# A change to a kernel

A Trainium2 kernel in raw Bass. Each change is traced through the code before it is run; then its result is given, and at the end why.

## The inputs

From the reference program:

~~~python
D_MODEL = 1024
BATCH = 1
SEQ = 512
DEPTH = 1
N_MEM = 256
D_MIX = D_MODEL
D_HYENA = D_MIX // 2
HYENA_GROUPS = 8
HYENA_ORDER = 2
D_MLSTM = D_MIX - D_HYENA
MLSTM_HEADS = 4
MLSTM_HEAD_DIM = D_MLSTM // MLSTM_HEADS
MLSTM_CHUNK = 64
FILTER_BANDS = 16
FILTER_EMB = 1 + 2 * FILTER_BANDS
FILTER_HIDDEN = 64
FILTER_DIRS = 2
FILTER_CH = HYENA_ORDER * FILTER_DIRS * D_HYENA
FILTER_OUT_SCALE = 0.05
DECAY_TARGET = 1e-2
SHORT_DECAY_PCT = 0.3
LONG_DECAY_PCT = 1.5
XATTN_HEADS = 4
XATTN_HEAD_DIM = D_MODEL // XATTN_HEADS
D_FF = 4 * D_MODEL
EPS = 1e-6
HY_COLS = (HYENA_ORDER + 1) * D_HYENA
ML_QK_COLS = 2 * D_MLSTM
ML_GATE_COLS = 4 * MLSTM_HEADS
D_IN_PROJ = HY_COLS + ML_QK_COLS + 2 * D_MLSTM + ML_GATE_COLS
CHUNK = 64
CONV_WIDTH = D_MODEL
CONV_GROUPS = 16
CONV_K = 3
LRU_WIDTH = D_MODEL
LRU_HEADS = 16
LRU_HEAD_DIM = LRU_WIDTH // LRU_HEADS
LRU_CONV_K = 4
LRU_C = 8.0
D_FF_2 = ((-(-8 * D_MODEL // 3)) + 255) // 256 * 256
RMS_EPS = 1e-6
def setup_inputs(seed=0):
    out = dict(first_inputs(seed))
    for name, value in second_inputs(seed + 1).items():
        if name != "x":
            out[name + "_2"] = value
    return out
def setup_inputs(seed=0):
    import zlib
    import numpy as np
    out = dict(_drawn_inputs(seed))
    spreads = {}
    factors = {'hy_filt_freq1': 8.0,
     'hy_filt_freq2': 8.0,
     'hy_norm_g': 4.124,
     'ml_conv_b': 4.245,
     'ml_norm_g': 3.862,
     'norm_x_g': 8.0,
     'norm_mem_g': 8.0,
     'norm_ff_g': 2.793,
     'lru_ba_2': 24.096,
     'lru_bx_2': 8.0,
     'gate_bias_2': 8.0,
     'ln2_g_2': 4.804}
    for name, (base, spread) in spreads.items():
        noise = np.random.default_rng([zlib.crc32(name.encode()), seed]).standard_normal(out[name].shape)
        drawn = base * np.exp(spread * noise) if base else spread * noise
        out[name] = jnp.asarray(drawn.astype(out[name].dtype))
    for name, factor in factors.items():
        out[name] = (out[name] * factor).astype(out[name].dtype)
    return out
~~~

## The kernel

This version passes the check below. Parts that the changes do not touch are left out, as marked.

~~~python
import math
from contextlib import ExitStack
import numpy as np
import concourse.bass as bass
from concourse import mybir
F32 = mybir.dt.float32
F32R = mybir.dt.float32r
ALU = mybir.AluOpType
ACT = mybir.ActivationFunctionType
AX = mybir.AxisListType
P = 128
T = 512
TT = T // P
# ... lines 14 to 17 left out
EPS = 1e-6
RING = 4
STRIP = 8 * P
N_VO, N_SPEC, N_GATE, N_QK, N_Z, N_HY = 8, 3, 1, 8, 12, 4
# ... lines 22 to 24 left out
S_GATE = S_SPEC + N_SPEC
S_QK = S_GATE + N_GATE
S_Z = S_QK + N_QK
S_HY = S_Z + N_Z
# ... lines 29 to 37 left out
HY_STRIPS = ((S_HY + 1, S_HY + 5, S_HY + 6, S_HY + 7), tuple(range(S_HY + 12, S_HY + 16)))
# ... lines 39 to 54 left out
STEPS = 4 * 2 * TT
# ... lines 56 to 68 left out
NCOL = 304
assert _n <= NCOL
KB = 1024
# ... lines 72 to 76 left out
class Chain:
    def __init__(self, eng, sem):
        self.eng, self.sem, self.n, self.off = eng, sem, 0, 0
    def add(self, ins):
        ins.then_inc(self.sem, 1)
        self.n += 1
    def sync(self):
        self.eng.wait_ge(self.sem, self.off + self.n)
# ... lines 85 to 102 left out
def build(nc, A, out):
    ctx = ExitStack()
    with ctx:
        def at(name, cols, offset, dt=F32):
            return nc.alloc_sbuf_tensor_at("m_" + name, [P, cols], dt, offset=SBUF0 + offset)
        def sem(name):
            return ctx.enter_context(nc.semaphore(name))
# ... lines 110 to 113 left out
        XH = at("XH", KT * T, 64 * KB, F32R)
# ... lines 115 to 117 left out
        YM = at("YM", 4 * T, 32 * KB, F32R)
# ... lines 119 to 136 left out
        TM = at("TM", 16 * T, 96 * KB)
        VX = at("VX", 4 * TT * (P + 1), 128 * KB)
        QK = at("QK", 8 * T, 136 * KB + 128)
# ... lines 140 to 147 left out
        gX = at("gX", 2 * T, 112 * KB)
        gY = at("gY", 2 * T, 116 * KB)
        sel = at("sel", 4 * P, 192 * KB + 3584)
        sel_r = at("sel_r", 4 * P, 192 * KB + 3584, F32R)
        gMH = at("gMH", 2 * T, 112 * KB, F32R)
        gML = at("gML", 2 * T, 42 * KB, F32R)
        ZH = at("ZH", TT * T, 136 * KB + 128, F32R)
        ZL = at("ZL", TT * T, 144 * KB + 128, F32R)
        QH = at("QH", 8 * T, 120 * KB, F32R)
        QL = at("QL", 8 * T, 32 * KB, F32R)
        skip = at("skip", 2 * T, 120 * KB)
        qs = at("qs", 4 * T, 64 * KB)
        x_res = at("x_res", KT * T, 136 * KB + 128)
        ftmp = at("ftmp", 2 * T, 188 * KB + 128)
        memf = at("memf", KT * MEM, 56 * KB)
        mem_sq = at("mem_sq", KT * MEM, 48 * KB)
        NH = at("NH", KT * MEM, 48 * KB, F32R)
# ... lines 165 to 192 left out
        sums = at("sums", 16, small + 256 + (NCOL + 4 * P) * 4)
# ... lines 194 to 197 left out
        s0 = at("s0", T, small + 9760)
        s1 = at("s1", T, small + 11808)
        ex = [s0, s1, at("ex2", T, 116 * KB), at("ex3", T, 118 * KB)]
        acc = at("acc", T, small + 13856)
        coef = at("coef", 2 * P, small + 13856, F32R)
        misc = at("misc", 80, small + 15904)
        def col(name, k=0, rows=P):
            return const[0:rows, COL[name] + k:COL[name] + k + 1]
        def dcol(name, k):
            return const[:, bass.ds(k + COL[name], 1)]
        ps = ctx.enter_context(nc.psum_tensor("ps", [P, 8, T], F32))
        def tile(buf, k):
            return buf[:, k * T:(k + 1) * T]
# ... lines 211 to 219 left out
        def f(ap):
            return ap.bitcast(F32)
# ... lines 222 to 225 left out
        pe_done = sem("pe_done")
# ... lines 227 to 270 left out
        squared = sem("squared")
# ... lines 272 to 276 left out
        vo_kept = sem("vo_kept")
# ... lines 278 to 280 left out
        z_kept = sem("z_kept")
# ... lines 282 to 293 left out
        m_w = sem("m_w")
        m_out = sem("m_out")
        m_outused = sem("m_outused")
        m_o = sem("m_o")
        m_sums = sem("m_sums")
# ... lines 299 to 304 stand in the diff
        z_high = sem("z_high")
        z_ready = sem("z_ready")
        freq = sem("freq")
        q_sum = sem("q_sum")
        q_hi = sem("q_hi")
        p_ready = sem("p_ready")
        p_last = sem("p_last")
        sq_in = sem("sq_in")
        sq_out = sem("sq_out")
        mix_hi = sem("mix_hi")
        i_used = sem("i_used")
        i_even = sem("i_even")
# ... lines 317 to 352 left out
        def causal(n):
            d, j = n // TT % 2, n % TT
            return slice(0, (j + 1) * P) if d else slice(j * P, T)
        def weights(n, tt=None):
# ... lines 357 to 395 left out
        def _(pool):
            def low(slot):
                for part in range(2):
                    c = slice(slot * STRIP + part * (STRIP // 2), slot * STRIP + (part + 1) * (STRIP // 2))
                    nc.gpsimd.tensor_tensor(w_lo[:, c], raw[:, c], f(w_hi[:, c]), ALU.subtract).then_inc(lo_ready, 1)
            def lows(first, end):
                full, rest = divmod(end - first, RING)
                if full:
                    with pool.Fori(0, full) as i:
                        for u in range(RING):
                            pool.wait_ge(hi_ready, i * RING + (first + u + 1))
                            low((first + u) % RING)
                for n in range(end - rest, end):
                    pool.wait_ge(hi_ready, n + 1)
                    low(n % RING)
            def product_low(o, j):
                pool.wait_ge(q_hi, o * TT + j + 1)
                b = (j % 2) * 2
                nc.gpsimd.tensor_tensor(QL[:, 2 * j * T:(2 * j + 2) * T], qs[:, b * T:(b + 2) * T],
                                        f(QH[:, 2 * j * T:(2 * j + 2) * T]), ALU.subtract).then_inc(p_ready, 1)
            for part in range(2):
                pool.wait_ge(hi_first, part + 1)
                c = slice(part * T, (part + 1) * T)
                nc.gpsimd.tensor_tensor(w_lo[:, c], raw[:, c], f(w_hi[:, c]), ALU.subtract).then_inc(lo_ready, 1)
            lows(1, S_HY + 6)
            product_low(0, 0)
            lows(S_HY + 6, S_HY + 8)
            product_low(0, 1)
            product_low(0, 2)
            lows(S_HY + 8, S_HY + 16)
            product_low(1, 0)
            lows(S_HY + 16, S_HY + 17)
            product_low(1, 1)
            product_low(1, 2)
            lows(S_HY + 17, N_STRIPS)
        @block.tensor
        def _(pe):
            def three(dst, slot, k, xh, xl, first, last):
                c = slice(slot * STRIP + k * P, slot * STRIP + (k + 1) * P)
                pe.matmul(dst, w_hi[:, c], xh, start=first, stop=False)
# ... lines 436 to 458 left out
            def unit(q):
# ... lines 460 to 464 left out
                elif q == 1:
                    pe.wait_ge(c_inv, 1)
                elif q == 4:
# ... lines 468 to 525 left out
            for s in range(5):
# ... lines 527 to 533 left out
                for part in ((0, 1), (1, 0), (0, 1), (0, 1), (0,))[s]:
# ... lines 535 to 547 left out
                    if s == 0 and part == 0:
                        pe.wait_ge(vo_kept, N_VO)
                        pe.wait_ge(mem_sum, 1)
                        pe.matmul(ps[:, 4, 0:MEM], ones, s0[:, 0:MEM], start=True, stop=True).then_inc(norm_all, 1)
# ... lines 552 to 562 left out
            def z_turn(m):
                pe.wait_ge(z_conv, m + 1)
                if m:
                    pe.wait_ge(z_kept, m)
# ... lines 567 to 592 left out
            pe.wait_ge(qk_free, N_QK + 2)
# ... lines 594 to 603 left out
            def outputs(unit):
                hd, d = divmod(unit, 2)
                pe.wait_ge(m_w, TT * (unit + 1))
                if unit:
                    pe.wait_ge(m_outused, unit)
                else:
                    pe.wait_ge(g_colsv, 1)
                for tt in range(TT):
                    js = range(tt, TT) if d else range(tt + 1)
                    for j in js:
                        v = (hd * TT + j) * (P + 1)
                        mm = pe.matmul(ps[:, 6 + tt // 2, (tt % 2) * 256:(tt % 2) * 256 + P + 1],
                                       weights(unit * TT + j, tt), VX[:, v:v + P + 1],
                                       start=(j == js[0]), stop=(j == js[-1]))
                mm.then_inc(m_out, 1)
            row(0)
            pe.wait_ge(evac, E_Z)
            for n in range(STEPS):
# ... lines 622 to 624 left out
                pe.matmul(ps[:, n % 2, r], QK[:, (4 + hd) * T + j * P:(4 + hd) * T + (j + 1) * P],
                          QK[:, hd * T + r.start:hd * T + r.stop], start=True, stop=True).then_inc(m_qk, 1)
# ... lines 627 to 633 left out
            def back(first, count0, qs=range(4)):
                for q in qs:
                    b = 6 + q % 2
                    if q >= 2:
                        pe.wait_ge(mixed, count0 + q - 1)
                    for tt in range(TT):
                        c = (first + q) * T + tt * P
                        mm = pe.transpose(ps[:, b, tt * P:(tt + 1) * P], TM[:, c:c + P], ident)
                    mm.then_inc(y_back, 1)
            def keys(i):
                n = K_STRIPS[i]
                pe.wait_ge(lo_ready, (n + 1) * 2)
                if i == 1:
                    pe.wait_ge(z_kept, N_Z)
# ... lines 648 to 651 left out
                for k in range(KT):
                    c = slice(k * MEM, (k + 1) * MEM)
# ... lines 654 to 656 left out
            def values(i):
# ... lines 658 to 661 left out
                for mt in range(2):
                    for kk in range(2):
                        k = i % 4 * 2 + kk
                        a = slice(k * MEM + mt * P, k * MEM + (mt + 1) * P)
                        c = slice(n % RING * STRIP + kk * T, n % RING * STRIP + (kk + 1) * T)
# ... lines 667 to 670 left out
            def forward(o, j):
                n = HY_STRIPS[o][j // 2]
                pe.wait_ge(lo_ready, (n + 1) * 2)
                for part in range(2):
                    i = 2 * j + part
# ... lines 676 to 681 left out
                    half = (part + j // 2) % 2
                    for k in range(2):
                        mm = three(ps[:, b, :], n % RING, (j % 2) * 4 + part * 2 + k,
                                   tile(ZH, k * 2 + half), tile(ZL, k * 2 + half), k == 0, k == 1)
                    mm.then_inc(pe_done if part and j % 2 else freq, 1)
            def inverse(o, j):
                n = HY_STRIPS[o][2 + j // 2]
                pe.wait_ge(lo_ready, (n + 1) * 2)
                if j < TT - 1:
                    pe.wait_ge(p_ready, o * (TT - 1) + j + 1)
# ... lines 692 to 701 stand in the diff
                    for k in range(2):
                        mm = three(ps[:, 4 + half * 2 + k, :], n % RING, (j % 2) * 4 + part * 2 + k,
                                   tile(QH, 2 * j + part), tile(QL, 2 * j + part), j == 0, j == 3)
                if j % 2:
                    mm.then_inc(pe_done, 1)
            pe.wait_ge(evac, E_WOUT)
            pe.wait_ge(mem_ready, KT)
            keys(0)
            pe.wait_ge(z_ready, 2)
            pe.wait_ge(m_w, STEPS)
# ... lines 712 to 721 stand in the diff
            for j in range(TT):
                inverse(0, j)
            for i in range(4, KT):
                keys(i)
            pe.wait_ge(z_ready, 4)
            pe.wait_ge(kv_out, KT)
            for j in range(TT):
                forward(1, j)
            for j in range(TT):
# ... lines 731 to 736 stand in the diff
                               k == 4, k == 3)
                return mm
            for u in range(4):
                pe.wait_ge(lo_ready, (S_WOUT + u + 1) * 2)
                if u % 2 == 0:
# ... lines 742 to 748 stand in the diff
                mm = wout_part(0, (k,))
            mm.then_inc(pe_done, 1)
            for u in range(1, N_SQ):
                if u >= 4:
                    pe.wait_ge(lo_ready, (S_WOUT + u + 1) * 2)
# ... lines 754 to 757 left out
            def scores(hd):
                if hd == 0:
                    pe.wait_ge(evac, E_WQ + 2)
                elif hd == 1:
# ... lines 762 to 803 left out
            def ff_up(c, i):
                for u in range(4):
                    first = isinstance(c, int) and i == 0 and u == 0
# ... lines 807 to 822 left out
            def in_turn(i):
                for v in range(2):
                    mt = i * 2 + v
                    first = isinstance(mt, int) and mt == 0
# ... lines 827 to 874 left out
        def _(act):
            def high(n, slot, count):
                act.wait_ge(landed[slot], count * 16)
                c = slice(slot * STRIP, (slot + 1) * STRIP)
                act.activation(w_hi[:, c], raw[:, c], ACT.Copy).then_inc(hi_ready, 1)
            def ahead(n):
                m = n + 3
                if m < N_STRIPS:
                    high(m, m % RING, m // RING + 1)
# ... lines 884 to 886 left out
            def root(n, dst=rstd):
                act.wait_ge(norm_inv, n + 1)
                c = slice(0, MEM if n == 0 else T)
                act.activation(dst[:, c], s0[:, c], ACT.Sqrt).then_inc(norm_rstd, 1)
# ... lines 891 to 894 left out
            def tiles_out(r, s, e, gain, dh, first=0, second=None):
                for u in range(KT):
# ... lines 897 to 899 left out
                    if dh is not None:
                        act.activation(tile(dh, u), tile(h, u), ACT.Copy, scale=gain(u)).then_inc(x_high, 1)
                    if u >= 2:
                        act.wait_ge(summed, 8 * r + u - 1)
                    act.activation((s0, s1)[u % 2][:], tile(h, u), ACT.Square).then_inc(squared, 1)
                    if second is not None:
                        if u:
                            act.wait_ge(summed_two, u)
                        act.activation(e1[:], tile(h, u), ACT.Square, scale=second(u)).then_inc(squared_two, 1)
# ... lines 909 to 911 left out
            act.activation(misc[64:P, 72:73], hid[64:P, 0:1], ACT.Copy).then_inc(achain, 1)
            def x_highs(i):
                act.wait_ge(ld_x[i], 16)
                for k in (2 * i, 2 * i + 1):
                    act.activation(tile(XH, k), tile(x_in, k), ACT.Copy, scale=col("mix_g", k)).then_inc(f_xh, 1)
# ... lines 917 to 919 left out
            def unit_high(q):
                act.wait_ge(f_fold, q + 1)
                act.activation(tap_pair(0, q), (evens_, odds)[q % 2][q // 2 % 2][:], ACT.Copy).then_inc(f_hi, 1)
            act.wait_ge(landed[0], 16)
            for part in range(2):
                c = slice(part * T, (part + 1) * T)
                act.activation(w_hi[:, c], raw[:, c], ACT.Copy).then_inc(hi_first, 1)
# ... lines 927 to 950 left out
            act.activation(hneg[:, 1:T], hid[:, 1:T], ACT.Copy, scale=col("sgn")).then_inc(f_neg, 1)
            ahead(1)
            act.wait_ge(c_inv, 1)
            act.activation(misc[:, 76:80], misc[:, 72:76], ACT.Sqrt).then_inc(c_root, 1)
# ... lines 955 to 980 left out
            for tt in range(TT):
                act.activation(tokens(TM, 12 * T)[:, :, tt, :], heads(4 + tt), ACT.Sigmoid,
                               scale=misc[:, 76 + tt:77 + tt]).then_inc(vo_kept, 1)
            def spectrum(s):
                if s % 2 == 0:
                    ahead(S_SPEC + s // 2)
                if s == 0:
                    act.wait_ge(norm_all, 2)
                    for i in range(2):
                        act.activation(coef[0:1, i * P:(i + 1) * P], ones[0:1, :], ACT.Copy, scale=1.0 - 0.5 * i
# ... lines 991 to 995 left out
                for part in range(2 if s < 4 else 1):
                    for o in range(2):
                        dst = HB[:, o * T:(o + 1) * T] if s == 4 else tile((Hc, Hs)[part], o * TT + s)
                        ins = act.activation(dst, ps[:, (s % 2) * 4 + part * 2 + o, :], ACT.Copy)
                        if o == 1 and (part == 1 or s == 4):
                            ins.then_inc(spec_out, 1)
                        else:
                            ins.then_inc(achain, 1)
            def memory_highs(first, end):
                for k in range(first, end):
                    c = slice(k * MEM, (k + 1) * MEM)
                    act.wait_ge(mem_n, k + 1)
                    act.activation(NH[:, c], memf[:, c], ACT.Copy).then_inc(mem_high, 1)
            spectrum(0)
            act.wait_ge(norm_inv, 1)
            act.activation(s1[:, MEM:2 * MEM], s0[:, MEM:2 * MEM], ACT.Sqrt).then_inc(norm_rstd, 1)
            act.wait_ge(norm_inv, 2)
            act.activation(rstd[:], xs[:, T:2 * T], ACT.Sqrt).then_inc(norm_rstd, 1)
# ... lines 1014 to 1018 left out
            act.activation(misc[:, 8:16], misc[:, 0:8], ACT.Exp, scale=-1.0).then_inc(sp_exp, 1)
# ... lines 1020 to 1023 left out
            def silu(u):
                act.wait_ge(conv, u + 1)
                act.activation(tile(QK, u), cbuf[:, (u % 2) * T:(u % 2 + 1) * T], ACT.Silu).then_inc(qk_free, 1)
            ahead(S_GATE)
            act.wait_ge(g_abs, 1)
            act.activation(gX[0:4, :], gX[0:4, :], ACT.Exp, scale=-1.0).then_inc(g_exp, 1)
# ... lines 1030 to 1039 stand in the diff
                    act.activation(gMH[0:4, :], gM[0:4, :], ACT.Copy).then_inc(g_high, 1)
                    act.wait_ge(ld_sel, 16)
                    act.activation(sel_r[0:4, :], sel[0:4, :], ACT.Copy).then_inc(g_high, 1)
            def keep(m):
                act.wait_ge(z_turned, m + 1)
                act.activation(tile(TM, m), ps[:, 4, :], ACT.Copy).then_inc(z_kept, 1)
            def out_squares(hd):
                act.wait_ge(m_o, hd + 1)
                squared = tile(QK, hd) if hd < 3 else tile(qs, 0)
                for tt in range(TT):
                    c = slice((12 + hd) * T + tt * P, (12 + hd) * T + (tt + 1) * P)
                    act.activation(squared[:, tt * P:(tt + 1) * P], TM[:, c], ACT.Square,
                                   accum_out=sums[:, hd * TT + tt:hd * TT + tt + 1]).then_inc(m_sums, 1)
            ahead(S_Z)
            ahead(S_Z + 1)
            keep(0)
            ahead(S_Z + 2)
            def behind(n):
# ... lines 1058 to 1062 left out
                if n > 2 * TT and n % (2 * TT) == 7:
                    out_squares(n // (2 * TT) - 1)
            act.wait_ge(g_colsv, 1)
            for n in range(STEPS):
# ... lines 1067 to 1071 left out
                act.activation(ex[n % 4][:, causal(n)], ps[:, 5, causal(n)], ACT.Exp, bias=misc[:, c:c + 1]
                               ).then_inc(m_exp, 1)
                behind(n)
            for n in range(STEPS, STEPS + 4):
                behind(n)
            def z_highs(o, k):
                act.wait_ge(z_sum, 2 * o + k + 1)
                c = slice(2 * k * T, (2 * k + 2) * T)
                act.activation(ZH[:, c], qs[:, c], ACT.Copy).then_inc(z_high, 1)
            def keys_out(i):
                act.wait_ge(pe_done, K_STRIPS[i] + 1)
                act.activation(K[:, i * MEM:(i + 1) * MEM], ps[:, K_BANKS[i], 0:MEM], ACT.Copy
                               ).then_inc(kv_out, 1)
            def values_out(side):
                act.wait_ge(pe_done, V_STRIPS[4 * side + 3] + 1)
                for mt in range(2):
                    act.activation(V[:, mt * D + side * T:mt * D + (side + 1) * T], ps[:, 2 * side + mt, :], ACT.Copy
                                   ).then_inc(kv_out, 1)
            act.wait_ge(m_w, STEPS)
            keep(N_Z - 2)
            z_highs(0, 0)
            z_highs(0, 1)
# ... lines 1094 to 1109 stand in the diff
                for tt in (k, 2 + k):
                    act.wait_ge(sq_in, 2 * k + tt // 2 + 1)
                    act.activation(tile(qs, tt), TM[:, 0:4 * T].rearrange("p (j t c) -> p j t c", j=4, t=TT)[:, :, tt, :],
                                   ACT.Square).then_inc(sq_out, 1)
            keys_out(0)
# ... lines 1115 to 1136 stand in the diff
            keys_out(5)
            ahead(S_HY + 9)
            keys_out(6)
            ahead(S_HY + 10)
            z_highs(1, 1)
# ... lines 1142 to 1157 stand in the diff
            squares_out(1)
            ahead(S_HY + 18)
            values_out(0)
# ... lines 1161 to 1168 stand in the diff
                act.wait_ge(y_back, 4 + q + 1)
                b = 6 + q % 2
                act.activation(XH[:, q * T:q * T + HALF], ps[:, b, 0:HALF], ACT.Copy, scale=col("hy_g", q)
                               ).then_inc(achain, 1)
                act.activation(XH[:, q * T + HALF:(q + 1) * T], ps[:, b, T - 1:HALF - 1:-1], ACT.Copy,
                               scale=col("hy_g", q)).then_inc(mix_hi, 1)
            tiles_out(0, S_WOUT, E_WOUT, lambda k: col("x_g", k), YH, first=1)
            root(2)
            squares(S_WQ, N_SQ // 4)
            def exps(hd):
# ... lines 1179 to 1182 left out
                for tt in range(TT):
                    c = b * TT * MEM + tt * MEM
                    act.activation(PR[:, c:c + MEM], ps[:, (1 - b) * 6 + tt // 2, (tt % 2) * MEM:(tt % 2 + 1) * MEM],
                                   ACT.Exp, bias=misc[:, b * 16 + 4 + tt:b * 16 + 5 + tt], scale=1.0 / 16,
                                   accum_out=misc[:, b * 16 + 8 + tt:b * 16 + 9 + tt]).then_inc(s_exp, 1)
            exps(0)
            exps(1)
            for hd in range(4):
# ... lines 1191 to 1193 left out
                c = slice(hd % 2 * 2 * T, (hd % 2 * 2 + 2) * T)
                act.activation(PT[:, c], ps[:, 2:4, :].rearrange("p a b -> p (a b)"), ACT.Copy).then_inc(s_tcopy, 1)
                if hd < 2:
                    exps(hd + 2)
            tiles_out(1, S_XO, E_XO, lambda k: col("ff_g", k), YH)
# ... lines 1199 to 1201 left out
            tiles_out(2, S_FF + 56, E_FF + 56, lambda k: col("gain2", k), XH, second=lambda k: col("fin_g", k))
            def lru_turn(mt):
# ... lines 1204 to 1210 left out
                act.activation(xtap[:], pX[:, 3:T + 3], ACT.Identity, bias=col("cbb", mt), scale=col("cb3", mt)
# ... lines 1212 to 1214 left out
                act.activation(uH[:], t2[1][:], ACT.Copy).then_inc(u_high, 1)
                act.wait_ge(a_in, mt + 1)
                act.activation(atap[:], pA[:, 2:T + 2], ACT.Copy, scale=col("ca2", mt)).then_inc(a_tap, 1)
                ahead(n + 3)
                act.wait_ge(a_full, mt + 1)
                act.activation(tile(AH, mt), yA[:], ACT.Copy).then_inc(a_high, 1)
                ahead(n + 4)
                act.wait_ge(pe_done, n + 6)
                act.activation(t2[6][:], ps[:, 5, :], ACT.Sigmoid, bias=col("ba", mt)).then_inc(achain, 1)
                act.activation(t2[7][:], ps[:, 6, :], ACT.Sigmoid, bias=col("bx", mt)).then_inc(gates_free, 1)
                ahead(n + 5)
                act.wait_ge(gates_free, mt + 1)
                act.activation(t2[8][:], t2[6][:], ACT.Exp, scale=col("rate", mt)).then_inc(lru_a, 1)
                act.activation(t2[10][:], t2[6][:], ACT.Tanh, scale=col("rate", 8 + mt)).then_inc(achain, 1)
# ... lines 1229 to 1233 left out
                act.activation(l_root[:], s0[:], ACT.Sqrt).then_inc(lru_r, 1)
# ... lines 1235 to 1238 left out
            with act.Fori(0, KT) as m:
                for u in range(4):
                    ahead_in(m, 4, S_MG + u)
                    if u % 2 == 0:
                        act.wait_ge(mg_in, m * 2 + (u // 2 + 1))
                        act.activation((s0, s1)[u // 2][:], (s0, s1)[u // 2][:], ACT.Sigmoid).then_inc(mg_sig, 1)
# ... lines 1245 to 1263 left out
        def _(dve):
            ch = Chain(dve, dchain)
            def split(dh, dl, src, scale, done, n_done=1):
                ch.add(dve.tensor_scalar(dh, src, scale, None, ALU.mult))
                ch.sync()
                dve.scalar_tensor_tensor(dl, src, scale, f(dh), ALU.mult, ALU.subtract).then_inc(done, 1)
            def norm_start(n):
# ... lines 1271 to 1273 left out
                dve.reciprocal(s0[:], s1[:]).then_inc(norm_inv, 1)
# ... lines 1275 to 1304 left out
            def x_low(k):
                dve.wait_ge(f_xh, k + 1)
                dve.scalar_tensor_tensor(tile(XL, k), tile(x_in, k), col("mix_g", k), f(tile(XH, k)),
                                         ALU.mult, ALU.subtract).then_inc(x_ready, 1)
# ... lines 1309 to 1320 left out
            def folded(pair):
# ... lines 1322 to 1327 left out
                dve.tensor_tensor(odd[:], sd_a[:], odd[:], ALU.subtract).then_inc(f_fold, 1)
# ... lines 1329 to 1351 left out
            dve.reciprocal(misc[:, 72:76], misc[:, 68:72]).then_inc(c_inv, 1)
# ... lines 1353 to 1366 left out
            dve.tensor_scalar(s1[:, 0:MEM], ps[:, 4, 0:MEM], 1.0 / D, EPS, ALU.mult, ALU.add).then_inc(n_read, 1)
            dve.wait_ge(norm_all, 2)
            dve.tensor_scalar(xs[:, 0:T], ps[:, 5, :], 1.0 / D, EPS, ALU.mult, ALU.add).then_inc(n_read, 1)
            dve.wait_ge(n_read, 2)
            dve.reciprocal(s0[:, MEM:2 * MEM], s1[:, 0:MEM]).then_inc(norm_inv, 1)
            dve.reciprocal(xs[:, T:2 * T], xs[:, 0:T]).then_inc(norm_inv, 1)
# ... lines 1373 to 1377 left out
            for k in range(KT):
                c = slice(k * MEM, (k + 1) * MEM)
                dve.wait_ge(mem_high, k + 1)
                dve.tensor_tensor(NL[:, c], memf[:, c], f(NH[:, c]), ALU.subtract).then_inc(mem_ready, 1)
# ... lines 1382 to 1416 left out
            def qk_convolved(u):
                dve.wait_ge(pe_done, S_QK + u + 1)
# ... lines 1419 to 1434 left out
            for d in range(2):
# ... lines 1436 to 1438 left out
                ins = dve.tensor_tensor(gA[g, d * T:(d + 1) * T], ps[q, 2, :], rstd[q, :], ALU.mult)
                if d:
                    ins.then_inc(evac, 1)
# ... lines 1442 to 1466 left out
            for u in range(1, N_QK):
                qk_convolved(u)
                if u == 4:
                    dve.wait_ge(g_high, 1)
                    dve.tensor_tensor(gML[g, :], gM[g, :], f(gMH[g, :]), ALU.subtract).then_inc(g_low, 1)
            def z_convolved(m):
# ... lines 1473 to 1484 left out
                ch.add(dve.scalar_tensor_tensor(cbuf[:, 0:HALF], pbuf[:, 2:HALF + 2], col("tc2", m),
                                                cbuf[:, T:T + HALF], ALU.mult, ALU.add))
                dve.scalar_tensor_tensor(cbuf[:, HALF:T], pbuf[:, T + 1:HALF + 1:-1], col("tc2", m),
                                         cbuf[:, 2 * T - 1:T + HALF - 1:-1], ALU.mult, ALU.add).then_inc(z_conv, 1)
            dve.wait_ge(conv, N_QK)
            dve.wait_ge(qk_free, N_QK + 2)
            z_convolved(0)
            dve.wait_ge(g_cols, 1)
            dve.tensor_copy(misc[:, 0:64], ps[:, 7, 0:64]).then_inc(g_colsv, 1)
            dve.wait_ge(g_colsv, 1)
            def weigh(n):
# ... lines 1496 to 1498 left out
                c = slice(j * P, (j + 1) * P)
# ... lines 1500 to 1506 left out
            def outputs(unit):
                hd, d = divmod(unit, 2)
                dve.wait_ge(m_out, unit + 1)
                num = ps[:, 6:8, :].rearrange("p a (b c) -> p (a b) c", b=2)
                den, inv = misc[:, 64:68], misc[:, 72:76]
                raw_den = num[:, :, P:P + 1].rearrange("p a c -> p (a c)")
                ch.sync()
                ch.add(dve.tensor_tensor(den, raw_den, misc[:, 32 + d * 16 + hd:48 + d * 16:4], ALU.max))
                ch.sync()
                ch.add(dve.scalar_tensor_tensor(den, raw_den, -1.0, den, ALU.mult, ALU.max))
                ch.sync()
                ch.add(dve.reciprocal(inv, den))
                ch.sync()
                if d == 0:
                    r = inv.rearrange("p (a c) -> p a c", c=1).to_broadcast([P, TT, P])
                    ins = dve.tensor_tensor(acc[:].rearrange("p (a c) -> p a c", a=TT), num[:, :, 0:P], r, ALU.mult)
                else:
                    for tt in range(TT):
                        c = slice(tt * P, (tt + 1) * P)
                        ins = dve.scalar_tensor_tensor(acc[:, c], num[:, tt, 0:P], misc[:, 72 + tt:73 + tt], acc[:, c],
                                                       ALU.mult, ALU.add)
                        if tt < TT - 1:
                            ch.add(ins)
                ins.then_inc(m_outused, 1)
                ch.sync()
                dve.wait_ge(m_outused, unit + 1)
                if d == 0:
                    return
                dve.wait_ge(vo_kept, 4 + hd + 1)
# ... lines 1536 to 1550 stand in the diff
                for half, op in enumerate((ALU.add, ALU.subtract)):
                    ins = dve.tensor_tensor(v3(tile(qs, 2 * k + half)), tview(0, k), tview(0, 2 + k), op)
                    if half:
                        ins.then_inc(z_sum, 1)
                    else:
                        ch.add(ins)
            def z_lows(o, k):
                dve.wait_ge(z_high, 2 * o + k + 1)
                c = slice(2 * k * T, (2 * k + 2) * T)
                dve.tensor_tensor(ZL[:, c], qs[:, c], f(ZH[:, c]), ALU.subtract).then_inc(z_ready, 1)
            dve.wait_ge(z_kept, 4)
            dve.wait_ge(m_w, STEPS)
            z_sums(0)
            z_sums(1)
# ... lines 1565 to 1584 stand in the diff
                    dve.wait_ge(mix_hi, q + 1)
                    dve.scalar_tensor_tensor(tile(XL, 4 + q), ps[:, 6 + q % 2, :], col("ml_g", q), f(tile(XH, 4 + q)),
                                             ALU.mult, ALU.subtract).then_inc(mixed, 1)
            dve.wait_ge(z_kept, N_Z)
            ta, tb = ftmp[:, 0:T], ftmp[:, T:2 * T]
            for o in range(2):
                for j in range(TT):
# ... lines 1592 to 1595 left out
                    ch.add(dve.tensor_tensor(s0[:], zc, hc, ALU.mult))
                    dve.tensor_tensor(ta, zc, hs, ALU.mult).then_inc(z_used, 1)
                    if j % 2:
                        dve.wait_ge(pe_done, HY_STRIPS[o][j // 2] + 1)
                    else:
                        dve.wait_ge(freq, o * 6 + (2, 0, 5)[j])
                    ch.add(dve.tensor_tensor(s1[:], zs, hs, ALU.mult))
                    dve.tensor_tensor(tb, zs, tile(HB, o) if j == 0 else hc, ALU.mult).then_inc(z_used, 1)
                    ch.sync()
                    dve.wait_ge(z_used, (o * TT + j + 1) * 2)
                    if j >= 2:
                        dve.wait_ge(p_ready, o * (TT - 1) + j - 1)
                    elif o and j == 0:
                        dve.wait_ge(p_ready, TT - 1)
                    b = (j % 2) * 2
                    ch.add(dve.tensor_tensor(tile(qs, b), s0[:], s1[:], ALU.subtract))
# ... lines 1612 to 1619 stand in the diff
                dve.wait_ge(p_last, o + 1)
                dve.wait_ge(p_ready, (o + 1) * (TT - 1))
# ... lines 1622 to 1642 stand in the diff
                        ch.add(dve.tensor_reduce(misc[:, tt * 8:(tt + 1) * 8],
                                                 tile(qs, tt).rearrange("p (a c) -> p a c", a=8), AX.X, ALU.add))
                if o == 0:
                    z_lows(1, 0)
                    z_lows(1, 1)
                    dve.wait_ge(z_ready, 4)
            ch.sync()
# ... lines 1650 to 1655 stand in the diff
                zg = tview(0, tt).rearrange("p j (g c) -> p j g c", g=2)
                ins = dve.tensor_tensor(zg, zg, r, ALU.mult)
                if tt < TT - 1:
                    ch.add(ins)
            ins.then_inc(y_ready, 1)
            for q in range(4):
                dve.wait_ge(y_back, 4 + q + 1)
                b = 6 + q % 2
                dve.wait_ge(mix_hi, 4 + q + 1)
                for at0, src in ((0, ps[:, b, 0:HALF]), (HALF, ps[:, b, T - 1:HALF - 1:-1])):
                    c = slice(q * T + at0, q * T + at0 + HALF)
                    ins = dve.scalar_tensor_tensor(YM[:, c], src, col("hy_g", q), f(XH[:, c]), ALU.mult, ALU.subtract)
                    if at0:
                        ins.then_inc(mixed, 1)
                    else:
                        ch.add(ins)
            def add_square(r, u):
                dve.wait_ge(squared, 8 * r + u + 1)
                x = (s0, s1)[u % 2]
# ... lines 1675 to 1679 left out
            def residual(r, first_s, first_e, gain, dh, dl, src=h):
                ch.sync()
                for u in range(KT):
# ... lines 1683 to 1686 left out
                    dve.scalar_tensor_tensor(tile(dl, u), tile(h, u), gain(u), f(tile(dh, u)), ALU.mult, ALU.subtract
# ... lines 1688 to 1692 left out
            residual(0, S_WOUT, E_WOUT, lambda k: col("x_g", k), YH, YL, x_res)
# ... lines 1694 to 1699 left out
            def maxima(hd):
# ... lines 1701 to 1703 left out
                for b in range(2):
                    ch.add(dve.tensor_reduce(misc[:, m + 2 * b:m + 2 * b + 2],
# ... lines 1706 to 1715 left out
            def normalised(hd):
# ... lines 1717 to 1720 left out
                for tt in range(TT):
                    c = hd % 2 * TT * MEM + tt * MEM
                    x = PR[:, c:c + MEM]
                    ins = dve.tensor_scalar(x, x, misc[:, m + 12 + tt:m + 13 + tt], None, ALU.mult)
                    if tt < TT - 1:
                        ch.add(ins)
                ins.then_inc(s_prob, 1)
# ... lines 1728 to 1761 left out
            for u in range(KT):
# ... lines 1763 to 1767 left out
                dve.scalar_tensor_tensor(tile(XL, u), tile(h, u), col("gain2", u), f(tile(XH, u)),
                                         ALU.mult, ALU.subtract).then_inc(x_ready, 1)
# ... lines 1770 to 1785 left out
            dve.reciprocal(s0[:], acc[:]).then_inc(norm_inv, 1)
# ... lines 1787 to 1793 left out
            for mt in range(KT):
# ... lines 1795 to 1809 left out
                dve.tensor_tensor(uL[:], t2[1][:], f(uH[:]), ALU.subtract).then_inc(u_pair, 1)
# ... lines 1811 to 1829 left out
                dve.tensor_tensor(tile(AL, mt), yA[:], f(tile(AH, mt)), ALU.subtract).then_inc(a_ready, 1)
# ... lines 1831 to 1836 left out
                dve.scalar_tensor_tensor(s0[:], a_sq[:], 1.0, t2[10][:], ALU.add, ALU.mult).then_inc(lru_q, 1)
# ... lines 1838 to 1872 left out
            for size in FFN_CHUNKS:
                with ch.loop(size // 2, 4) as i:
                    for u in range(4):
# ... lines 1876 to 1879 left out
                        dve.tensor_tensor(s0[:], ps[:, u, :], rstd[:], ALU.mult).then_inc(evac, 1)
# ... lines 1881 to 1944 left out
def kernel(**inputs):
# ... lines 1946 to 1962 left out
    for at, g in ((0, 1), (32, 3), (64, 0), (96, 2)):
# ... lines 1964 to 1981 left out
    both = np.stack([gate, up], axis=1)
    at = 0
# ... lines 1984 to 2043 left out
~~~

## The check

Each version is built for the chip and then run in the instruction-level simulator with its race detector on. The run must end, and the outputs must be finite and agree with the reference within bounds. A version can fail by a data race, a semaphore race, a deadlock, NaN or inf, wrong values, a read of memory that it has not written, or a refusal by the build. The simulator fills memory that was never written with NaN and refuses most reads of bytes that still belong to an earlier tile.

## Change 1, to the kernel above

~~~diff
--- before.py
+++ after.py
@@ -299,6 +299,8 @@
         n_inv = sem("n_inv")
         n_root = sem("n_root")
         y_ready = sem("y_ready")
+        y_scaled = sem("y_scaled")
+        gates_two = sem("gates_two")
         y_back = sem("y_back")
         mixed = sem("mixed")
         z_sum = sem("z_sum")
@@ -692,10 +694,10 @@
                 else:
                     pe.wait_ge(p_last, o + 1)
                 if j == 0:
-                    pe.wait_ge(mixed, 4)
                     if o:
                         pe.wait_ge(i_used, TT)
                     else:
+                        pe.wait_ge(m_outused, 8)
                         pe.wait_ge(kv_out, 4)
                 for part in range(2):
                     half = (part + j // 2) % 2
@@ -712,10 +714,7 @@
             forward(0, 0)
             forward(0, 1)
             keys(1)
-            pe.wait_ge(y_ready, 1)
-            back(12, 0, (0, 1))
             keys(2)
-            back(12, 0, (2, 3))
             keys(3)
             forward(0, 2)
             forward(0, 3)
@@ -731,6 +730,13 @@
                 inverse(1, j)
             for i in range(KT):
                 values(i)
+                if i == 3:
+                    pe.wait_ge(y_scaled, 16)
+                    pe.wait_ge(i_used, 2 * TT)
+                    back(12, 0, (0, 1))
+                elif i == 4:
+                    back(12, 0, (2, 3))
+            pe.wait_ge(mixed, 4)
             def wout_part(u, ks):
                 for k in ks:
                     mm = three(ps[:, u % 4, :], (S_WOUT + u) % RING, k, tile(XH, k), tile(XL if k >= 4 else YM, k),
@@ -742,7 +748,7 @@
                     pe.wait_ge(kv_out, KT + 2 + u)
                 wout_part(u, range(4, KT))
                 if u == 2:
-                    pe.wait_ge(y_ready, 2)
+                    pe.wait_ge(y_ready, 1)
                     back(0, 4)
             for k in range(4):
                 pe.wait_ge(mixed, 4 + k + 1)
@@ -1030,10 +1036,12 @@
             act.wait_ge(g_exp, 1)
             act.activation(gX[0:4, :], gX[0:4, :], ACT.Ln, bias=1.0).then_inc(g_ln, 1)
             silu(0)
-            ahead(S_QK)
+            for u in range(3):
+                ahead(S_QK + u)
             for u in range(1, N_QK):
-                ahead(S_QK + u)
                 silu(u)
+                if u + 2 < N_QK:
+                    ahead(S_QK + u + 2)
                 if u == 3:
                     act.wait_ge(g_rows, 1)
                     act.activation(gE[0:4, :], gE[0:4, :], ACT.Exp, scale=-1.0).then_inc(g_em, 1)
@@ -1094,16 +1102,13 @@
             keep(N_Z - 1)
             ahead(S_HY)
             act.wait_ge(z_ready, 2)
-            out_squares(3)
-            act.wait_ge(n_inv, 1)
-            act.activation(misc[:, 0:16], misc[:, 16:32], ACT.Sqrt).then_inc(n_root, 1)
             def product_high(o, j):
                 act.wait_ge(q_sum, o * TT + j + 1)
                 b = (j % 2) * 2
                 act.activation(QH[:, 2 * j * T:(2 * j + 2) * T], qs[:, b * T:(b + 2) * T], ACT.Copy
                                ).then_inc(q_hi, 1)
-            def evens(o):
-                act.wait_ge(pe_done, HY_STRIPS[o][3] + 1)
+            def evens():
+                act.wait_ge(pe_done, HY_STRIPS[1][3] + 1)
                 for k in range(2):
                     act.activation(tile(ftmp, k), ps[:, 4 + k, :], ACT.Copy).then_inc(i_even, 1)
             def squares_out(k):
@@ -1115,22 +1120,21 @@
             ahead(S_HY + 1)
             keys_out(1)
             ahead(S_HY + 2)
-            for q in range(4):
-                act.wait_ge(y_back, q + 1)
-                act.activation(tile(XH, 4 + q), ps[:, 6 + q % 2, :], ACT.Copy, scale=col("ml_g", q)
-                               ).then_inc(mix_hi, 1)
             product_high(0, 0)
             ahead(S_HY + 3)
             keys_out(2)
             keys_out(3)
             ahead(S_HY + 4)
             product_high(0, 1)
+            out_squares(3)
             ahead(S_HY + 5)
             product_high(0, 2)
             ahead(S_HY + 6)
             product_high(0, 3)
             ahead(S_HY + 7)
-            evens(0)
+            act.wait_ge(n_inv, 1)
+            act.activation(misc[:, 0:16], misc[:, 16:32], ACT.Sqrt).then_inc(n_root, 1)
+            act.wait_ge(n_root, 1)
             keys_out(4)
             ahead(S_HY + 8)
             z_highs(1, 0)
@@ -1142,16 +1146,25 @@
             keys_out(7)
             ahead(S_HY + 11)
             ahead(S_HY + 12)
+            def scaled(hd):
+                for tt in range(TT):
+                    c = slice((12 + hd) * T + tt * P, (12 + hd) * T + (tt + 1) * P)
+                    r = misc[:, hd * TT + tt:hd * TT + tt + 1]
+                    act.activation(TM[:, c], TM[:, c], ACT.Copy, scale=r).then_inc(y_scaled, 1)
+            scaled(0)
             product_high(1, 0)
             ahead(S_HY + 13)
+            scaled(1)
             product_high(1, 1)
+            scaled(2)
             product_high(1, 2)
             ahead(S_HY + 14)
+            scaled(3)
             product_high(1, 3)
             act.dma_start(x_res[:].rearrange("p (k t) -> p k t", k=KT), A["x"].rearrange("k p t -> p k t")
                           ).then_inc(ld_h, 16)
             ahead(S_HY + 15)
-            evens(1)
+            evens()
             ahead(S_HY + 16)
             squares_out(0)
             ahead(S_HY + 17)
@@ -1161,8 +1174,11 @@
             ahead(S_HY + 19)
             act.wait_ge(n_inv, 2)
             act.activation(misc[:, 0:32], misc[:, 32:64], ACT.Sqrt).then_inc(n_root, 1)
-            for n in range(20, 24):
-                ahead(S_HY + n)
+            for q in range(4):
+                act.wait_ge(y_back, q + 1)
+                act.activation(tile(XH, 4 + q), ps[:, 6 + q % 2, :], ACT.Copy, scale=col("ml_g", q)
+                               ).then_inc(mix_hi, 1)
+                ahead(S_HY + 20 + q)
             values_out(1)
             ahead(S_WOUT)
             for q in range(4):
@@ -1536,15 +1552,23 @@
                 o = tile(TM, 12 + hd)
                 dve.tensor_tensor(o, o, acc[:], ALU.mult).then_inc(m_o, 1)
                 dve.wait_ge(m_o, hd + 1)
+            def tview(first, tt):
+                return TM[:, first * T:(first + 4) * T].rearrange("p (j t c) -> p j t c", j=4, t=TT)[:, :, tt, :]
             for n in range(STEPS):
                 weigh(n)
                 if n % TT == 1 and n > TT:
                     outputs(n // TT - 1)
+                if n == STEPS - 2:
+                    dve.wait_ge(z_kept, 8)
+                    for k in range(2):
+                        dve.tensor_tensor(tview(4, k), tview(4, k), tview(4, 2 + k), ALU.add).then_inc(gates_two, 1)
+                    for k in range(2):
+                        dve.wait_ge(gates_two, k + 1)
+                        dve.scalar_tensor_tensor(tview(4, 2 + k), tview(4, 2 + k), -2.0, tview(4, k), ALU.mult, ALU.add
+                                                 ).then_inc(gates_two, 1)
                 for m in range(1, N_Z):
                     if min(first_step((m + 1) * KT) + 1, STEPS - 1) == n:
                         z_convolved(m)
-            def tview(first, tt):
-                return TM[:, first * T:(first + 4) * T].rearrange("p (j t c) -> p j t c", j=4, t=TT)[:, :, tt, :]
             def v3(ap):
                 return ap.rearrange("p (j c) -> p j c", c=P)
             def z_sums(k):
@@ -1565,20 +1589,12 @@
             z_lows(0, 0)
             z_lows(0, 1)
             dve.wait_ge(z_ready, 2)
-            outputs(7)
-            ch.sync()
-            dve.wait_ge(m_sums, 4 * TT)
-            ch.add(dve.tensor_scalar(misc[:, 16:32], sums[:], 1.0 / P, EPS, ALU.mult, ALU.add))
-            ch.sync()
-            dve.reciprocal(misc[:, 16:32], misc[:, 16:32]).then_inc(n_inv, 1)
-            dve.wait_ge(n_root, 1)
-            for hd in range(4):
-                o = tile(TM, 12 + hd).rearrange("p (a c) -> p a c", a=TT)
-                r = misc[:, hd * TT:(hd + 1) * TT].rearrange("p (a c) -> p a c", c=1).to_broadcast([P, TT, P])
-                ins = dve.tensor_tensor(o, o, r, ALU.mult)
-                if hd < 3:
-                    ch.add(ins)
-            ins.then_inc(y_ready, 1)
+            def mlstm_sums():
+                ch.sync()
+                dve.wait_ge(m_sums, 4 * TT)
+                ch.add(dve.tensor_scalar(misc[:, 16:32], sums[:], 1.0 / P, EPS, ALU.mult, ALU.add))
+                ch.sync()
+                dve.reciprocal(misc[:, 16:32], misc[:, 16:32]).then_inc(n_inv, 1)
             def mlstm_lows():
                 for q in range(4):
                     dve.wait_ge(y_back, q + 1)
@@ -1612,8 +1628,10 @@
                     ch.sync()
                     dve.tensor_tensor(tile(qs, b + 1), ta, tb, ALU.add).then_inc(q_sum, 1)
                     dve.wait_ge(q_sum, o * TT + j + 1)
-                    if o == 0 and j == 0:
-                        mlstm_lows()
+                    if o == 0 and j == 1:
+                        outputs(7)
+                    elif o == 0 and j == 3:
+                        mlstm_sums()
                 dve.wait_ge(q_hi, (o + 1) * TT)
                 c = slice(2 * (TT - 1) * T, 2 * TT * T)
                 dve.tensor_tensor(QL[:, c], qs[:, 2 * T:4 * T], f(QH[:, c]), ALU.subtract).then_inc(p_last, 1)
@@ -1622,21 +1640,26 @@
                 dve.wait_ge(pe_done, HY_STRIPS[o][3] + 1)
                 for k in range(2):
                     ch.sync()
-                    dve.wait_ge(i_even, 2 * o + k + 1)
+                    if o == 0:
+                        dve.wait_ge(gates_two, 4)
+                        both, diff = tview(4, k), tview(4, 2 + k)
+                        ch.add(dve.tensor_tensor(v3(s0[:]), v3(ps[:, 4 + k, :]), both, ALU.mult))
+                        ch.add(dve.tensor_tensor(v3(s1[:]), v3(ps[:, 6 + k, :]), diff, ALU.mult))
+                        dve.tensor_tensor(v3(ta), v3(ps[:, 4 + k, :]), diff, ALU.mult).then_inc(i_used, 1)
+                        dve.tensor_tensor(v3(tb), v3(ps[:, 6 + k, :]), both, ALU.mult).then_inc(i_used, 1)
+                        ch.sync()
+                        dve.wait_ge(i_used, 2 * k + 2)
+                        ch.add(dve.tensor_tensor(tile(qs, 2 * k), s0[:], s1[:], ALU.add))
+                        dve.tensor_tensor(tile(qs, 2 * k + 1), ta, tb, ALU.add).then_inc(z_sum, 1)
+                        dve.wait_ge(z_sum, 3 + k)
+                        continue
+                    dve.wait_ge(i_even, k + 1)
                     for x, op in ((s0, ALU.add), (s1, ALU.subtract)):
                         dve.tensor_tensor(x[:], tile(ftmp, k), ps[:, 6 + k, :], op).then_inc(i_used, 1)
-                    dve.wait_ge(i_used, o * TT + 2 * k + 2)
+                    dve.wait_ge(i_used, TT + 2 * k + 2)
                     for tt, x in ((k, s0), (2 + k, s1)):
-                        ins = dve.tensor_tensor(tview(0, tt), v3(x[:]), tview(4 + 4 * o, tt), ALU.mult)
-                        if o:
-                            ins.then_inc(sq_in, 1)
-                        else:
-                            ch.add(ins)
-                    ch.sync()
-                    if o:
-                        dve.wait_ge(sq_in, 2 * k + 2)
-                    else:
-                        z_sums(k)
+                        dve.tensor_tensor(tview(0, tt), v3(x[:]), tview(8, tt), ALU.mult).then_inc(sq_in, 1)
+                    dve.wait_ge(sq_in, 2 * k + 2)
                 if o:
                     for n, tt in enumerate((0, 2, 1, 3)):
                         dve.wait_ge(sq_out, n + 1)
@@ -1650,6 +1673,7 @@
             ch.add(dve.tensor_scalar(misc[:, 0:32], misc[:, 0:32], 1.0 / 64, EPS, ALU.mult, ALU.add))
             ch.sync()
             dve.reciprocal(misc[:, 32:64], misc[:, 0:32]).then_inc(n_inv, 1)
+            mlstm_lows()
             dve.wait_ge(n_root, 2)
             for tt in range(TT):
                 r = misc[:, tt * 8:(tt + 1) * 8].rearrange("p (j g c) -> p j g c", j=4, c=1).to_broadcast([P, 4, 2, 64])
~~~

### Trace

1. The hunks, in order.
 - Semaphores `y_scaled` and `gates_two` are added.
 - PE `inverse`: `mixed` 4 becomes `m_outused` 8, for o = 0 only (banks 4 to 7).
 - PE: `back(12, ...)` leaves the keys and goes into `values`, after i = 3 and i = 4, behind `y_scaled` 16 and `i_used` 8. `mixed` 4 follows it.
 - PE: the later `y_ready` wait drops from 2 to 1.
 - ACT: `ahead(S_QK + u)` is issued two strips earlier.
 - ACT: `out_squares(3)` moves from before all products to after `product_high(0, 1)`. The Sqrt into `misc[:, 0:16]` moves after `product_high(0, 3)`. `evens` serves o = 1 only. The head scaling moves to ACT as `scaled`. The `XH` copies move to the end.
 - DVE: `gates_two` arithmetic on TM tiles 4 to 7 at n = STEPS - 2. `outputs(7)` moves after product (0,1), `mlstm_sums` after (0,3), and `mlstm_lows` after the second `n_inv`. The o = 0 gating is refactored.

2. Gate algebra. STEPS = 32, so the hunk fires at n = 30. With a = `tview(4, k)` and b = `tview(4, 2 + k)`, the first operation leaves a+b, and the second leaves -2b + (a+b) = a-b. The former sums were (E+O)a + (E-O)b = E(a+b) + O(a-b) and (E+O)a - (E-O)b = E(a-b) + O(a+b). The new lines give `s0 + s1` = E·both + O·diff and `ta + tb` = E·diff + O·both, which are equal to them. `gates_two` ends at 4, matching `dve.wait_ge(gates_two, 4)`. Each gating product takes one PSUM operand and one SBUF operand, which VectorE allows.

3. Counts. For o = 0, `i_used` gets two per k, so 4 in all, and `inverse(1, 0)` waits TT = 4. For o = 1, `x[:]` adds two per k, reaching 8, and the wait `TT + 2 * k + 2` is 6 then 8. `i_even` now counts o = 1 only, and waits 1 and 2. `z_sum` runs 1, 2, then 3, 4 with `z_sum, 3 + k`, and ACT `z_highs(1, k)` waits 3 and 4. `y_scaled` is 4 heads by 4 = 16. `y_ready` now has one increment, and the wait is 1. These all agree.

4. Can the moved `m_outused` 8 stall? PE reaches `inverse(0, 0)` after all four `forward(0, j)`. DVE reaches `outputs(7)` after j = 1, which needs forwards 0 and 1 and `m_out` 8, issued earlier by PE. No cycle appears on the printed lines. The wait also closes the reuse of banks 6 and 7: DVE's read of unit 7 increments `m_outused` before PE writes there.

5. Late `back(12)`. It writes banks 6 and 7 after `i_used` 8, when DVE has read the o = 1 results there. `scaled(hd)` reads `misc[:, 0:16]` after ACT itself waits `n_root` 1. The `XH` copies target tiles 4 to 7 at 72 to 80 KB, and `qs` covers 64 to 72 KB, so the two do not meet. For q >= 2, `back` waits `mixed` 1 and 2, which come from `mlstm_lows` after `n_inv` 2. ACT's copies follow the same `n_inv`, so no loop is seen.

6. Moved `out_squares(3)`: what does it write? Its definition is untouched: `squared = tile(QK, hd) if hd < 3 else tile(qs, 0)`. For hd = 3 the four Square activations write `qs` columns 0 to 511. Before the change this scratch was free: the squares came ahead of the products, and DVE stood at `dve.wait_ge(n_root, 1)`, after the squares, before the product loop. That wait has been removed from DVE.

7. Who else uses `qs` tile 0 at the new place? The products use `b = (j % 2) * 2`, so j = 0 and j = 2 write tiles 0 and 1, and j = 1 and j = 3 write tiles 2 and 3. DVE by hand, for o = 0:
 - j = 0 writes `tile(qs, 0)`, `q_sum` 1.
 - j = 1 writes tiles 2 and 3, `q_sum` 2, then `outputs(7)` raises `m_o` to 4.
 - j = 2 does four multiplies, waits `z_used` 6 and `p_ready` 1, then issues `ch.add(dve.tensor_tensor(tile(qs, b), s0[:], s1[:], ALU.subtract))` with b = 0.
 ACT runs `product_high(0, 1)` at `q_sum` 2, then `out_squares(3)` waits `m_o` 4 and writes the same 512 columns.

8. Does any wait order these two writes? `m_o` 4 releases both sides: DVE passes its own `dve.wait_ge(m_o, hd + 1)` and goes on to j = 2 while ACT starts the squares. DVE's next wait on `m_sums` is in `mlstm_sums`, after j = 3. `p_ready` 1 comes from Pool's `product_low(0, 0)`, gated by `q_hi` 1, which ACT raised earlier. `freq` 5 comes from `forward(0, 2)`, whose strip S_HY + 5 is made high by `ahead(S_HY + 2)`, again before the squares on ACT. `keys(3)` precedes that forward; its strip constant is left out, but `keys_out(3)` also stands before `product_high(0, 1)` on ACT. Lines 676 to 681 and 1592 to 1595 are unseen; for them to close this they would need to wait for an ACT event after `out_squares(3)`, such as `m_sums` 16 or `q_hi` 3. `q_hi` 3 depends on this very product, so it cannot gate it.

9. A second conflict on the same bytes: Pool's `product_low(0, 0)` reads `qs[:, 0:2T]` after `q_hi` 1. ACT's squares wait `m_o` 4, and nothing on ACT between them waits `p_ready` 1. The DVE wait on `p_ready` 1 comes only at j = 2, after `m_o` 4 was raised. Pool's read and ACT's write are unordered too. The engines run in parallel and meet only through semaphores, as the Trainium skill's architecture page states.

10. Consequence if the overlap lands badly: squares overwrite the j = 2 product before `product_high(0, 2)` reads it, giving wrong values. The detector needs only the missing order.

11. Remaining places. `mlstm_sums` writes `misc[:, 16:32]` after `m_sums` 16, and the Sqrt reads it after `n_inv` 1. The earlier `ahead(S_QK + u)` depends on DMA lines left out, so no fault is asserted there.

12. Weighing. The algebra, counts and bank handovers hold. The unordered ACT writes to `qs` tile 0, against DVE's j = 2 write and Pool's (0,0) read, exist on every schedule. Wrong values are only possible, and behind the race. The forecast is a data race.

Verdict before the run: it fails with a data race (chance of passing: 5 in 100).

### Result

The version failed with a data race.

~~~text
RaceCondition: Single-core race (core 0)
WRITE(m_QH_99) without proper synchronization with prior op WRITE(m_TM_80) which is DVE instruction #350, but this WRITE is only synchronized with DVE instructions through #342.
Prior Instruction I-7539 : DVE TensorTensor wait:S[vo_kept]>=8 out=[dt.float32@m_TM_80_set+7680:[[8192, 128], [1, 512]]] in=[dt.float32@m_TM_80_set+7680:[[8192, 128], [1, 512]], dt.float32@m_acc_151_set:[[512, 128], [1, 512]]] op=AluOpType.mult  update:S[m_o]++1
Current Instruction I-5865 : ACT Activation wait:S[q_sum]>=2 out=[dt.float32r@m_QH_99_set+1024:[[4096, 128], [1, 1024]]] in=[dt.float32@m_qs_102_set+1024:[[2048, 128], [1, 1024]], 0, 1, 0] func=ActivationFunctionType.Copy  update:S[q_hi]++1
~~~

## Trying a fix

The message sets ACT's `product_high(0, 1)` write, `QH` columns 1024 to 2047, against DVE's `m_o` product on `TM` from column 7680, tile 15. `QH` starts at 120 KB, so its tiles 0 to 3 are `TM` tiles 12 to 15. `q_sum` 2 precedes `outputs(7)`. Moving `back(12, ...)` past the products set this off: order alone cannot save heads that must outlive `QH`, and heads 0 and 1 are lost without a race. The repair needs 8 KB elsewhere. The late copies leave `XH` tiles 4 to 7, 72 to 80 KB, empty until `y_back`; `qs` ends at 72 KB. Products j = 0 and 1 go there. The separate `qs` race of steps 6 to 9 is mended too: `acc` is free after `m_o` 4 and holds T columns.

~~~diff
--- before.py
+++ after.py
@@ -155,4 +155,6 @@
         ZL = at("ZL", TT * T, 144 * KB + 128, F32R)
         QH = at("QH", 8 * T, 120 * KB, F32R)
+        def q_high(j):
+            return XH[:, (4 + 2 * j) * T:(6 + 2 * j) * T] if j < 2 else QH[:, 2 * j * T:(2 * j + 2) * T]
         QL = at("QL", 8 * T, 32 * KB, F32R)
         skip = at("skip", 2 * T, 120 * KB)
@@ -415,5 +417,5 @@
                 b = (j % 2) * 2
                 nc.gpsimd.tensor_tensor(QL[:, 2 * j * T:(2 * j + 2) * T], qs[:, b * T:(b + 2) * T],
-                                        f(QH[:, 2 * j * T:(2 * j + 2) * T]), ALU.subtract).then_inc(p_ready, 1)
+                                        f(q_high(j)), ALU.subtract).then_inc(p_ready, 1)
             for part in range(2):
                 pool.wait_ge(hi_first, part + 1)
@@ -704,5 +706,5 @@
                     for k in range(2):
                         mm = three(ps[:, 4 + half * 2 + k, :], n % RING, (j % 2) * 4 + part * 2 + k,
-                                   tile(QH, 2 * j + part), tile(QL, 2 * j + part), j == 0, j == 3)
+                                   tile(q_high(j), part), tile(QL, 2 * j + part), j == 0, j == 3)
                 if j % 2:
                     mm.then_inc(pe_done, 1)
@@ -1054,5 +1056,5 @@
             def out_squares(hd):
                 act.wait_ge(m_o, hd + 1)
-                squared = tile(QK, hd) if hd < 3 else tile(qs, 0)
+                squared = tile(QK, hd) if hd < 3 else acc
                 for tt in range(TT):
                     c = slice((12 + hd) * T + tt * P, (12 + hd) * T + (tt + 1) * P)
@@ -1106,5 +1108,5 @@
                 act.wait_ge(q_sum, o * TT + j + 1)
                 b = (j % 2) * 2
-                act.activation(QH[:, 2 * j * T:(2 * j + 2) * T], qs[:, b * T:(b + 2) * T], ACT.Copy
+                act.activation(q_high(j), qs[:, b * T:(b + 2) * T], ACT.Copy
                                ).then_inc(q_hi, 1)
             def evens():
~~~

The heads keep `TM` tiles 12 to 15, and all four readers and writers of the product highs share one placement. ACT has waited for the last `z_turned` before its first write there, and `y_back` follows PE's last read, so both handovers are ordered. `acc` passes through `m_o` 4 and back through `m_sums` 16. No count changes. The main risk is a left-out tensor likely sharing 72 to 80 KB, or another fault hidden by this one. Chance of passing: 77 in 100.

The patched version passed the check.

The run confirms the patch as a whole, in the simulator, not on a chip. Neither the `QH` move nor the `acc` hunk was tested alone. The patch cures the fault, adds no wait and gives up no part of the change. The try's "Moving `back(12, ...)` past the products set this off" names only half of it: the reported pair also needs the move of `outputs(7)` to after `q_sum` 2. That the earlier readers of `XH` tiles 4 to 7 all come before the last `z_turned` rests on left-out lines.

## Why change 1 failed

Where two buffers share bytes, a write through one must be ordered after the other's last use of what those bytes hold, unless the same instruction makes that use in place. Before the change `act.wait_ge(y_back, q + 1)`, for every head, stood ahead of `product_high(0, 0)`, so the heads had left `TM`. The change moved those waits behind the products. It also moved `outputs(7)` behind the product j = 1, so `q_sum` 2 is raised before DVE writes head 3 into `TM` tile 15, and nothing orders that write against `product_high(0, 1)`, which writes the same bytes.

A chip would be harmed. The Trainium skill's architecture page says engines run in parallel and meet only through semaphores; and ACT's own order puts the first overwrite before `scaled(0)` and `scaled(1)` read.

The trace in hindsight. The forecast was right, but for a cause other than the reported one: steps 6 to 9 blame `qs` tile 0, and no step computed the overlap of `QH` with `TM`.

Step 12 is false in "Wrong values are only possible, and behind the race": `product_high(0, 0)` spoils two heads before `scaled` reads them, whatever the schedule. Step 5 examined only the `misc` operand of `scaled`, not its `TM` operand. Step 1 also misstates the QK hunk: `ahead(S_QK + u)` followed `silu(u - 1)` and now follows `silu(u - 2)`, so for u from 2 it is issued one strip earlier, not two; this has no part in the fault.

The `qs` race is likely real, but the message does not show it and it was not run alone; step 8 partly rested on left-out lines. The patched version lacks it, since the squares of head 3 no longer go to `qs`.

To carry over. When a change delays the last reader or writer of a buffer, compute the byte range of every fixed-offset buffer that overlays it, and check that each later use of those bytes is still ordered after that delayed access, by a wait or by one engine's own order where that suffices; if it cannot be, give one of the buffers other bytes.
